# A change to a kernel

A Trainium2 kernel in raw Bass. Each change is traced through the code before it is run; then its result is given, and at the end why.

## The inputs

From the reference program:

~~~python
D_MODEL = 1024
BATCH = 1
SEQ = 512
DEPTH = 4
DEC_BATCH = 8
DEC_SEQ = 4
PAST_LEN = 1024
PAGE_SIZE = 128
N_MIXERS = 3
N_GLA_LAYERS = (DEPTH + 2) // 3
N_DSA_LAYERS = (DEPTH + 1) // 3
N_POOL_LAYERS = DEPTH // 3
RMS_EPS = 1e-6
GLA_HEADS = 4
GLA_KEY_DIM = D_MODEL // 2
GLA_VAL_DIM = D_MODEL
GLA_DK = GLA_KEY_DIM // GLA_HEADS
GLA_DV = GLA_VAL_DIM // GLA_HEADS
GLA_GATE_RANK = 16
GLA_GATE_TAU = 16.0
GLA_CHUNK = 64
GLA_IN = 2 * GLA_KEY_DIM + 2 * GLA_VAL_DIM + GLA_GATE_RANK
DSA_HEAD_DIM = 128
DSA_HEADS = D_MODEL // DSA_HEAD_DIM
DSA_WIDTH = DSA_HEADS * DSA_HEAD_DIM
IDX_HEADS = 4
IDX_DIM = 64
DSA_TOPK = 256
DSA_QBLOCK = 64
DSA_IN = 4 * DSA_WIDTH + IDX_HEADS * IDX_DIM + IDX_DIM + IDX_HEADS
POOL_WINDOWS = (2, 4, 8, 16)
POOL_GROUPS = len(POOL_WINDOWS)
POOL_WIDTH = D_MODEL
POOL_GROUP_WIDTH = POOL_WIDTH // POOL_GROUPS
POOL_STATE = max(POOL_WINDOWS) - 1
kernel_name = 'hybrid_gla_dsa_pool_decode_step'
~~~

The reference program's inputs, by name, type and shape:

~~~text
x_prompt: float32 [1, 512, 1024]
x_sample: float32 [8, 4, 1024]
state_gla: float32 [2, 8, 4, 128, 256]
cache_k: float32 [1, 80, 128, 8, 128]
cache_v: float32 [1, 80, 128, 8, 128]
cache_idx_k: float32 [1, 80, 128, 64]
state_pool: float32 [1, 8, 15, 1024]
page_table: int32 [8, 8]
gla_norm: float32 [2, 1024]
gla_w_in: float32 [2, 1024, 3088]
gla_w_a2: float32 [2, 16, 512]
gla_b_a: float32 [2, 512]
gla_out_norm: float32 [2, 256]
gla_w_out: float32 [2, 1024, 1024]
dsa_norm: float32 [1, 1024]
dsa_w_in: float32 [1, 1024, 4420]
dsa_w_out: float32 [1, 1024, 1024]
pool_norm: float32 [1, 1024]
pool_w_in: float32 [1, 1024, 2048]
pool_w_grp: float32 [1, 4, 256, 256]
pool_scale: float32 [1, 1024]
pool_w_out: float32 [1, 1024, 1024]
final_norm: float32 [1024]
~~~

## The kernel

This version passes the check below. Parts that the changes do not touch are left out, as marked.

~~~python
from contextlib import ExitStack
import concourse.bass as bass
from concourse import mybir
F32 = mybir.dt.float32
F32R = mybir.dt.float32r
BF16 = mybir.dt.bfloat16
I32 = mybir.dt.int32
ALU = mybir.AluOpType
ACT = mybir.ActivationFunctionType
AX = mybir.AxisListType
P = 128
D = 1024
KT = D // P
SEQ, DB, DQ = 512, 8, 4
NS = DB * DQ
NP_T = SEQ // P
TILES = NP_T + 1
SMP = NP_T
TOK = SEQ + NS
HC = TOK // 2
PARTS = ((0, slice(0, HC)), (1, slice(HC, TOK)))
# ... lines 22 to 36 left out
STATE = 15
PADW = 16
# ... lines 39 to 41 left out
RAW, SPARE = 3, 4
EXP_LN = "natural_log_exp_and_others"
KINDS = (0, 1, 2, 0)
def rows(t):
    return NS if t == SMP else P
def cols(t):
    return slice(t * P, t * P + rows(t))
# ... lines 49 to 58 left out
def program(nc, plan, x_prompt, x_sample, state_gla, cache_k, cache_v, cache_idx_k, state_pool, page_table,
# ... lines 60 to 63 left out
    with ExitStack() as ctx:
# ... lines 65 to 70 left out
        def sig(name, *key, also=(), n=1):
            s = semaphore(name)
            count[name] = count.get(name, 0) + n
            for k in (key, ("all",)) + tuple(also):
                plan.value[(name,) + k] = count[name]
            return s, n
        def on(name, *key):
            return semaphore(name), plan.value[(name,) + key] if planned else 1
# ... lines 79 to 100 left out
        XT = sb("XT", [P, KT, TOK])
        pair_at = []
        H = []
# ... lines 104 to 107 left out
        raw = sb("raw", [P, RAW, 2048])
        w_hi = sb("w_hi", [P, 2, 2048], F32R)
        w_lo = sb("w_lo", [P, 2, 2048], F32R)
        spare = at("spare", [P, SPARE, 2048], F32, place["at"] - 2 * size([P, 2, 2048], F32))
        ident = sb("ident", [P, P])
# ... lines 113 to 132 left out
        ost = sb("ost", [P, 5, 20])
        ones = sb("ones", [P, P])
        gains = sb("gains", [P, len(KINDS) + 1, KT])
# ... lines 136 to 143 left out
        sq_sum = sb("sq_sum", [P, TOK])
        sq_new = sb("sq_new", [P, 2, HC])
        sq_end = place["at"]
        sq_junk = at("sq_junk", [P, D], BF16, sq_at + size([P, TOK], F32))
# ... lines 148 to 155 left out
        for L in (0, 3):
# ... lines 157 to 173 left out
        x_in = at("x_in", [P, TILES, D], F32, pair_at[1])
# ... lines 175 to 234 left out
        psum = ctx.enter_context(nc.psum_tensor("psum", [P, NBANK, 512], F32))
        wide = psum[:].rearrange("p b c -> p (b c)")
        items = []
        def f_item(key, w, c0, n, kk=KT):
# ... lines 239 to 244 left out
        for L, kind in enumerate(KINDS):
# ... lines 246 to 259 left out
            elif kind == 1:
# ... lines 261 to 269 left out
                order = []
# ... lines 271 to 297 left out
        index = {it[0]: n for n, it in enumerate(items)}
        weights = [it[0] for it in items if it[4] == "w"]
        pair_of = {key: n for n, key in enumerate(weights)}
        slot, before, held_by = {}, {}, {s: None for s in range(RAW)}
# ... lines 302 to 304 left out
        def spares_of(x):
            return RAW + x, RAW + 2 + x
        def free_from(s, first):
            if held_by[s] is None:
                return -1, s
            return index[first] - 0.5 if s >= RAW and items[index[held_by[s]]][4] == "w" else index[held_by[s]], s
        for n, it in enumerate(items):
            key, choice = it[0], list(range(RAW))
            if it[4] == "V":
                if key == values[0]:
                    held_by.update({s: (dsa_at, "g", 3) for s in range(RAW, RAW + SPARE)})
# ... lines 316 to 319 left out
            slot[key], before[key], held_by[s] = s, held_by[s], key
        last_spare = [[k for k in values if slot[k] in spares_of((first_out + x) % 2)][-1] for x in range(2)]
        def held(s):
            return raw[:, s, :] if s < RAW else spare[:, s - RAW, :]
        def raw_view(key):
            kk, w = items[index[key]][2:4]
            return held(slot[key])[:, 0:kk * w].rearrange("p (k n) -> p k n", k=kk)
        def pair_view(t, key):
            kk, w = items[index[key]][2:4]
            return t[:, pair_of[key] % 2, 0:kk * w].rearrange("p (k n) -> p k n", k=kk)
        def pieces(key):
            kk, w = items[index[key]][2:4]
            n = 4 if w > P else 1
# ... lines 333 to 339 stand in the diff
        block = ctx.enter_context(nc.Block())
        @block.sync
        def _(sp):
            sp.dma_start(ptab[:], page_table.rearrange("(a b) c -> a (b c)", a=1)).then_inc(*sig("page_table", n=16))
            def tokens_in(t):
                src = x_prompt[0, t * P:(t + 1) * P, :] if t < NP_T else x_sample.rearrange("b q d -> (b q) d")
                sp.dma_start(x_in[0:rows(t), t, :], src).then_inc(*sig(f"x_in{t}", n=16))
            def norm_gain(L):
                src = (gla_norm[0], dsa_norm[0], pool_norm[0], gla_norm[1], final_norm)[L]
                sp.dma_start(gains[:, L, :], src.rearrange("(k p) -> p k", p=P), allow_slow_non_contiguous=True)\
                    .then_inc(*sig("gain", L, n=16))
            def small(L):
                j = L // 3
                if KINDS[L] == 0:
                    if j:
                        sp.wait_ge(*on("h_lo", (0, "out"), SMP, 1))
                    sp.dma_start(w_a2[:], gla_w_a2[j]).then_inc(*sig("gla_small", L, 0, n=16))
                    sp.dma_start(b_a[:], gla_b_a[j].rearrange("(h p) -> p h", p=P),
                                 allow_slow_non_contiguous=True).then_inc(*sig("gla_small", L, 1, n=16))
                    sp.dma_start(g_on[:], gla_out_norm[j].partition_broadcast(P)).then_inc(*sig("gla_small", L, n=16))
                if KINDS[L] == 2:
                    sp.dma_start(scale_p[:], pool_scale[j].rearrange("(k p) -> p k", p=P), allow_slow_non_contiguous=True)\
                        .then_inc(*sig("pool_small", n=16))
                    sp.wait_ge(*on("h_lo", (L - 1, "out"), SMP, 1))
                    sp.wait_ge(*on("stores_v", "all"))
                    sp.wait_ge(*on("stores_ik", "all"))
                    for t in range(TILES):
                        sp.wait_ge(*on(f"stores_k{t}", "all"))
                    sp.dma_start(old_rows[:], state_pool[j].rearrange("b r d -> (b r) d"))\
                        .then_inc(*sig("pool_old", n=16))
            def state_load(L, b):
                j = L // 3
                if b >= 3:
                    sp.wait_ge(*on(f"s_stored{b % 3}", L, b - 3))
                elif L:
                    sp.wait_ge(*on("h_lo", (L - 1, "out"), SMP, 1))
                sp.dma_start(s_in[:, b % 3], state_gla[j, b].rearrange("h k v -> k h v"))\
                    .then_inc(*sig(f"s_in{b % 3}", L, b, n=16))
            sp.wait_ge(*on("page_table"))
# ... lines 379 to 386 stand in the diff
                if old is not None:
                    if items[index[old]][4] != "w":
                        sp.wait_ge(*on("pages_used", old))
                    elif s < RAW:
# ... lines 391 to 397 stand in the diff
                        grp, pg, part = key[2] // (2 * NPAGE), key[2] // 2 % NPAGE, key[2] % 2
                        col = (4 * grp + (x if kind == "K" else 2 * part + x)) * NPAGE + pg
                        r = sp.value_load(ptab[0:1, col:col + 1], min_val=0, max_val=cache_k.shape[1] - 1)
                        if kind == "K":
                            page = cache_k[0, bass.ds(r, 1)].rearrange("a p h e -> (a p) (h e)")\
                                [:, part * BLK:(part + 1) * BLK]
                        else:
                            page = cache_v[0, bass.ds(r, 1)].rearrange("a p h e -> (a p) (h e)")
                        sp.dma_start(held(s)[:, x * w:(x + 1) * w], page).then_inc(*sig(f"raw{s}", key, n=16))
                if n == 1:
                    small(0)
                    for x in range(1, len(KINDS) + 1):
                        norm_gain(x)
                if KINDS[L] == 0:
                    for b in {(L, "g", 0): (0, 1, 2), (L, "out", 1): (3, 4), (L, "out", 2): (5, 6),
                              (L, "out", 3): (7,)}.get(key, ()):
                        state_load(L, b)
                if key == (L, "k", 0, 1) and KINDS[L] == 1:
                    sp.wait_ge(*on("proj", ("item", (L - 1, "out", 3))))
                    for col in range(DB * NPAGE):
                        r = sp.value_load(ptab[0:1, col:col + 1], min_val=0, max_val=cache_k.shape[1] - 1)
                        sp.dma_start(idx_pages[:, col, :], cache_idx_k[0, bass.ds(r, 1)].rearrange("a p n -> (a p) n"))\
                            .then_inc(*sig(f"idx_pages{col // (4 * NPAGE)}", n=16))
                if key == (L, "out", 3):
                    if L + 1 < len(KINDS):
                        small(L + 1)
            for t in (1, 3, SMP):
                for half in range(2):
                    sp.wait_ge(*on(f"y_out{half}", t))
                    c = slice(half * BLK, (half + 1) * BLK)
                    if t < NP_T:
                        dst = y_prompt[0, (t - 1) * P:(t + 1) * P, c].rearrange("(t p) d -> p t d", p=P)
                        src = y_out[:, t - 1:t + 1, c]
                    else:
                        dst, src = y_sample.rearrange("b q d -> (b q) d")[:, c], y_out[0:NS, t, c]
                    sp.dma_start(dst, src).then_inc(*sig("stores_y", t, half, n=16))
            for name in ("stores_pool", "stores_v", "stores_ik", "stores_gla", "stores_y"):
                sp.wait_ge(*on(name, "all"))
            for t in range(TILES):
                sp.wait_ge(*on(f"stores_k{t}", "all"))
            for s in range(3):
                sp.wait_ge(*on(f"s_stored{s}", "all"))
        @block.gpsimd
        def _(pool):
# ... lines 442 to 450 left out
            fill(ident[:], 0.0)
            select(ident[:], 1.0, 0, [[-1, P]], 1, ALU.not_equal)
            fill(eps[:], RMS_EPS)
            fill(one[:], 1.0)
            fill(ones[:], 1.0)
# ... lines 456 to 489 left out
            def gates_after(key):
                if KINDS[key[0]] == 1 and key[1] == "g":
                    return [x for x in (key[2] - 1, 3 if key[2] == 3 else -1) if x >= 0]
                return []
            def heads_of_first(L):
                for t in range(TILES):
# ... lines 496 to 504 left out
                                       rstd[:, SEQ:SEQ + 4 * DQ].rearrange("p (b q) -> p b q", b=4), ALU.mult)\
                        .then_inc(*sig("q_heads0", L))
            for n, key in enumerate(weights):
                if n == 2:
                    other_constants()
# ... lines 510 to 516 stand in the diff
                for x in gates_after(key):
                    for k in (2 * x, 2 * x + 1):
                        pool.wait_ge(*on("gate_raw", (key[0], "g", k), 1))
                        pool.tensor_tensor(gate_d[:, k, :], gate_d[:, k, :], rstd[:], ALU.mult)\
                            .then_inc(*sig("gate_mul", key[0], k))
        @block.tensor
        def _(pe):
# ... lines 524 to 535 left out
            def split_in(key, k):
                for x, p in enumerate(pieces(key)):
# ... lines 538 to 543 left out
            def inputs_in():
                for t in range(TILES):
                    pe.wait_ge(*on(f"x_in{t}"))
                    for half in range(2):
                        b = claim(next_bank(), ("xT", t, half), (f"xt{half}", t))
                        for k in range(4):
                            mm = pe.transpose(psum[:, b, k * P:k * P + rows(t)],
                                              x_in[0:rows(t), t, (4 * half + k) * P:(4 * half + k + 1) * P],
                                              ident[0:rows(t), 0:rows(t)])
                        mm.then_inc(*sig("xT", t, half))
# ... lines 554 to 559 stand in the diff
                b = claim(next_bank(banks), ("rstdT", L), ("rstd_tok", L))
                pe.wait_ge(*on("rstd", L, 1))
                for t in range(TILES):
                    mm = pe.matmul(psum[0:rows(t), b, t:t + 1], rstd[0:1, cols(t)], one[0:1, 0:1], start=True, stop=True)
                mm.then_inc(*sig("rstdT", L))
            def last_sums(L):
                b = claim(next_bank(range(3)), ("ss", L), ("ss_mean", L))
                for part in range(2):
                    pe.wait_ge(*on("sq_sum", L, KT - 2, part))
                    pe.wait_ge(*on("sq", L, KT - 1, part))
                pe.matmul(psum[:, b, SMP:TILES], sq_sum[:, 0:P], ones[:, 0:1], start=True, stop=True)
                for t in range(TILES):
                    out = psum[0:rows(t), b, t:t + 1]
                    pe.matmul(out, sq_sum[:, cols(t)], ones[:, 0:1], start=True, stop=False)
                    mm = pe.matmul(out, ss_y[:, cols(t)], ones[:, 0:1], start=False, stop=True)
                mm.then_inc(*sig("ss", L))
# ... lines 576 to 578 left out
            def part_job(name, m, reader_name, banks, lhs, rhs, kk, items_done=(), between=None, ready=None, parts=PARTS):
                for part, c in parts:
# ... lines 581 to 586 left out
                    mm.then_inc(*sig("proj", name, part, also=items_done if part else ()))
                    if between and part == 0:
                        between()
            def h_pair(L):
                hi, lo = H[L % 2]
                return lambda k, c: (hi[:, k, c], lo[:, k, c])
            def f_job(key, jobs, reader_name, banks, between=None, ready=None):
                wh, wl = pair_view(w_hi, key), pair_view(w_lo, key)
# ... lines 595 to 599 left out
                for x, (name, c0, m) in enumerate(jobs):
# ... lines 601 to 603 left out
            def t_job(keys, name, n, reader_name, banks, before_tile=None, ready=None):
                bs, k0 = [], 0
                hi, lo = H[name[0] % 2]
                for x, key in enumerate(keys):
                    wh, wl = pair_view(w_hi, key), pair_view(w_lo, key)
                    kk = items[index[key]][2]
                    for t in range(TILES):
# ... lines 611 to 623 left out
                        if x == len(keys) - 1:
                            mm.then_inc(*sig("proj", (name, t), also=last_t))
# ... lines 626 to 628 left out
            def out_proj(L, between=None):
# ... lines 630 to 637 left out
                def turn_blocks(x):
# ... lines 639 to 641 left out
                    for t in range(TILES):
# ... lines 643 to 645 left out
                        for y in range(2):
                            o = (x % 2) * HALF + y * P
                            mm = pe.transpose(psum[0:rows(t), b, o:o + P], x_gain[:, 2 * x + y, cols(t)], ident[:])
                        if x % 2:
                            mm.then_inc(*sig("yT", t, x // 2))
                order = blocks(L + 1)
                used = [m // 2 for m, _ in order]
                for i, (m, part) in enumerate(order):
                    x, key = m // 2, (L, "out", m // 2)
                    wh, wl = pair_view(w_hi, key), pair_view(w_lo, key)
                    done = x not in used[i + 1:]
                    def first(k, part, x=x, key=key, new=used.index(x) == i, ask=m == 0 or KINDS[L] == 2 and x == 0):
# ... lines 658 to 662 left out
                    part_job((L, "out", m), P, "resid", (next_bank(range(3) if last or between and i < 2 else range(NBANK)),),
                             lambda k: (wh[:, k, y * P:(y + 1) * P], wl[:, k, y * P:(y + 1) * P]), h_pair(L), KT,
                             ((("item", key),),) if done else (), None,
                             first, (PARTS[part],))
# ... lines 667 to 673 left out
            def out_transposes(L, t, half):
                pe.wait_ge(*on("o_norm", L, t))
                b = claim(next_bank(range(3, NBANK)), ("oT", L, t, half), ("oT_read", L, t, half))
                if t == SMP:
                    for x in range(2):
                        mm = pe.transpose(psum[:, b, x * P:(x + 1) * P], v_s[:, x * P:(x + 1) * P], ident[:])
                else:
                    for k in range(4):
                        kt = 4 * half + k
                        mm = pe.transpose(psum[:, b, k * P:(k + 1) * P], v_g[:, t, kt * P:(kt + 1) * P], ident[:])
                mm.then_inc(*sig("oT", L, t, half))
# ... lines 685 to 693 stand in the diff
                f_job((L, "a"), [((L, "a"), 0, RANK)], "a", range(NBANK))
                pe.wait_ge(*on("a", (L, "a"), 1))
                pe.wait_ge(*on("gla_small", L))
                bs = claim(next_bank(), ("z", L, "s"), ("z_read", L, "s"))
                for h in range(GH):
# ... lines 699 to 706 left out
                def turn_k():
                    pe.wait_ge(*on("k_gated", (L, "k", GH - 1), 1))
                    for t in range(TILES):
                        b = claim(next_bank(), ("kT", L, t), ("k_tok", L, t))
                        for h in range(GH):
                            mm = pe.transpose(psum[0:rows(t), b, h * P:(h + 1) * P], kg[:, h, cols(t)], ident[:])
# ... lines 713 to 717 left out
                def band(h):
                    return slice(h * NS, (h + 1) * NS)
                def gate_job(n):
                    m, part = n // 2, n % 2
                    key, y = (L, "g", m // 2), m % 2
                    wh, wl = pair_view(w_hi, key), pair_view(w_lo, key)
                    if n % 4 == 0:
                        pe.wait_ge(*on("split", key))
                    part_job((L, "g", m), P, "gate_dve", ((4, 5, 6, 6)[n % 4],),
                             lambda k: (wh[:, k, y * P:(y + 1) * P], wl[:, k, y * P:(y + 1) * P]), h_pair(L), KT,
                             ((("item", key),),) if n % 4 == 3 else (), parts=(PARTS[part],))
                def attend(t):
                    claim(6, ("att", L, t), ("att_m", L, t))
                    for h in range(GH):
                        mm = pe.matmul(psum[:, 6, h * P:(h + 1) * P], kg[:, h, cols(t)], qg[:, h, cols(t)],
# ... lines 733 to 764 left out
                def sequence(b):
# ... lines 766 to 775 left out
                    mm.then_inc(*sig("o", L, SMP, b, also=(((L, SMP),) if b == DB - 1 else ())))
# ... lines 777 to 811 left out
            def dsa(L):
# ... lines 813 to 842 left out
                for i, (c, b) in enumerate(steps):
# ... lines 844 to 851 left out
                    mm.then_inc(*sig("idx_s", L, c, b, also=(((L, c),) if b == DB - 1 else ())))
# ... lines 853 to 878 left out
                def project(f):
# ... lines 880 to 884 left out
                    if name == "v":
# ... lines 886 to 890 left out
                        mm.then_inc(*sig("proj", (key, x), also=((("item", key),),) if x == TILES - 1 else ()))
# ... lines 892 to 896 left out
                def turn_keys(u):
                    s = slot[(L, "K", u)]
                    pe.wait_ge(*on(f"raw{s}", (L, "K", u)))
                    for bl in range(4):
# ... lines 901 to 904 left out
                        mm.then_inc(*sig("pages_used", L, "kT", u, bl, also=(((L, "K", u),),) if bl == 3 else ()))
# ... lines 906 to 983 left out
                def value_page(grp, pg):
# ... lines 985 to 989 left out
                    for key in keys:
                        pe.wait_ge(*on(f"raw{slot[key]}", key))
# ... lines 992 to 997 left out
                    mm.then_inc(*sig("pages_used", keys[0], also=((keys[1],),)))
# ... lines 999 to 1029 left out
            def pooling(L):
# ... lines 1031 to 1046 left out
                for part, m in ((0, STATE), (1, NS)):
                    for half in range(2):
                        b = claim(next_bank(), ("rowsT", L, part, half), ("pool_rows", L, part, half))
                        for k in range(4):
                            kt = 4 * half + k
                            src = u_p[:, kt, PADW + SEQ - STATE:] if part == 0 else u_new[:, kt, :]
                            mm = pe.transpose(psum[0:m, b, k * P:(k + 1) * P], src, ident[:])
# ... lines 1054 to 1056 left out
                wh, wl = pair_view(w_hi, key), pair_view(w_lo, key)
# ... lines 1058 to 1068 left out
            inputs_in()
            for L, kind in enumerate(KINDS):
                (gla, dsa, pooling)[kind](L)
        @block.scalar
        def _(act):
            def copy(out, in_, scale=1.0):
                return act.activation(out, in_, ACT.Copy, scale=scale)
# ... lines 1076 to 1079 left out
            def split_hi(n):
                key = weights[n]
                act.wait_ge(*on(f"raw{slot[key]}", key))
                if key in ((dsa_at, "out", 0), (dsa_at, "out", 1)):
                    act.wait_ge(*on("pages_used", last_spare[key[2]]))
                if n >= 2:
                    act.wait_ge(*on("proj", ("item", weights[n - 2])))
                kk = items[index[key]][2]
# ... lines 1088 to 1109 stand in the diff
                    else:
                        copy(x_gain[:, m, c], XT[:, m, c], gains[:, L, m:m + 1]).then_inc(*sig("x_gain", m, part))
                    if m == KT - 1 and L == len(KINDS):
                        act.activation(ss_y[:, c], XT[:, m, c], ACT.Square).then_inc(*sig("sq", L, m, part))
                    elif m == 0:
                        act.activation(sq_sum[:, c], XT[:, m, c], ACT.Square).then_inc(*sig("sq", L, m, part))
                    else:
                        if i >= 2 and blocks(L)[i - 2][0]:
                            act.wait_ge(*on("sq_sum", L, *blocks(L)[i - 2]))
# ... lines 1119 to 1125 stand in the diff
                            act.wait_ge(*on("yT", t, 0))
                            copy(y_out[0:rows(t), t, 0:BLK], psum[0:rows(t), 3 + t, :]).then_inc(*sig("y_raw", t))
            def norm(L):
                for part, c in PARTS:
                    act.wait_ge(*on("ss_mean", L, part))
                    act.activation(ss_y[:, c], ss_mean[:, c], ACT.Ln).then_inc(*sig("rstd_ln", L, part))
                    act.wait_ge(*on("rstd_ln", L, part))
                    act.activation(ss_y[:, c], ss_y[:, c], ACT.Exp, scale=-0.5).then_inc(*sig("rstd_y", L, part))
            def rstd_rows(L):
                act.wait_ge(*on("rstdT", L))
                b = bank_of("rstdT", L)
                copy(rstd_tok[:, 0:NP_T], psum[:, b, 0:NP_T]).then_inc(*sig("rstd_tok", L, 0))
                copy(rstd_tok[0:NS, SMP:TILES], psum[0:NS, b, SMP:TILES]).then_inc(*sig("rstd_tok", L))
                act.wait_ge(*on("rstd_tok", L))
            def out_hi(L, t, half, tmp):
                act.wait_ge(*on("oT_read", L, t, half))
                n, k = rows(t), slice(0, KT) if t == SMP else slice(4 * half, 4 * half + 4)
                copy(H[L % 2][0][:, k, cols(t)],
                     tmp[:, 0:(k.stop - k.start) * n].rearrange("p (k t) -> p k t", k=k.stop - k.start))\
                    .then_inc(*sig("h_hi", (L, "out"), t, half))
            def f_out(name, out, mark, fn=ACT.Copy, sample=None):
                m = out.shape[0]
                pieces = [(0, slice(0, HC), out[:, 0:HC])]
                if sample is None:
                    pieces += [(1, slice(0, HC), out[:, HC:TOK])]
                else:
                    pieces += [(1, slice(0, SEQ - HC), out[:, HC:SEQ]), (1, slice(SEQ - HC, HC), sample)]
                for part, c, dst in pieces:
                    act.wait_ge(*on("proj", name, part))
                    act.activation(dst, psum[0:m, bank_of("proj", name, part), c], fn).then_inc(*sig(mark, name, part))
            def t_out(name, t, out, mark):
                act.wait_ge(*on("proj", (name, t)))
                copy(out, psum[0:rows(t), bank_of("proj", name, t), 0:out.shape[-1]], rstd_tok[0:rows(t), t:t + 1])\
# ... lines 1159 to 1162 left out
            def gla(L):
# ... lines 1164 to 1170 left out
                def v_rows(n):
# ... lines 1172 to 1174 left out
                    for x in range(2):
                        h = 2 * n + x
                        copy(v_s[h * NS:(h + 1) * NS, :],
                             psum[0:NS, bank_of("proj", (L, "v", n), SMP), x * GDV:(x + 1) * GDV],
                             rstd_tok[0:NS, SMP:TILES]).then_inc(*sig("v", (L, "v", n), SMP))
# ... lines 1180 to 1207 left out
                for t in range(NP_T):
                    act.wait_ge(*on("kT", L, t))
                    copy(k_tok[:, t, :], psum[:, bank_of("kT", L, t), :]).then_inc(*sig("k_tok", L, t))
# ... lines 1211 to 1216 left out
                def decay(c):
                    act.wait_ge(*on("s_sum", L, c))
                    for h in range(GH):
                        now = s_now[:, (c + 1) % 4, h * GDV:(h + 1) * GDV]
                        copy(now, now, fac[:, h, c:c + 1]).then_inc(*sig("s_now", L, c + 1))
                def squares(t):
                    act.wait_ge(*on("o_out", L, t))
                    if t == SMP:
                        act.wait_ge(*on("o_sq", L, NP_T - 1))
                        act.activation(sq_junk[:, 0:GDV], v_s[:], ACT.Square, accum_out=ost[:, 0, 16:17])\
                            .then_inc(*sig("o_sq", L, t))
                        return
                    if t:
                        act.wait_ge(*on("o_sq", L, t - 1))
                    for h in range(GH):
                        act.activation(sq_junk[:, h * GDV:(h + 1) * GDV], v_g[:, t, h * GDV:(h + 1) * GDV], ACT.Square,
                                       accum_out=ost[:, 0, 4 * t + h:4 * t + h + 1]).then_inc(*sig("o_sq", L, t))
# ... lines 1234 to 1241 left out
                def root(c, key):
                    act.wait_ge(*on("o_sq", L, key))
# ... lines 1244 to 1273 left out
            def dsa(L):
# ... lines 1275 to 1284 left out
                copy(ikw[0:NS, SMP, :], psum[0:NS, bank_of("ikwT", L, 1), 0:ID + IH]).then_inc(*sig("ikw", L, 1))
# ... lines 1286 to 1301 left out
                def k_rows(n):
                    for t in range(TILES):
# ... lines 1304 to 1310 left out
                        act.dma_start(dst.rearrange("t h e -> t (h e)")[:, n * BLK:(n + 1) * BLK],
                                      k_st[0:rows(t), t, :]).then_inc(*sig(f"stores_k{t}", n, n=16))
# ... lines 1313 to 1329 left out
                def k_turned(n):
                    for t in range(TILES):
                        act.wait_ge(*on("dkT", L, n, t))
                        src = psum[:, bank_of("dkT", L, n, t), :].rearrange("p (h t) -> p h t", h=4)[:, :, 0:rows(t)]
                        dst = k_d[:, 4 * n:4 * n + 4, cols(t)] if t < NP_T else ks_d[:, 4 * n:4 * n + 4, :]
                        copy(dst, src).then_inc(*sig("k_d", L, n, t))
# ... lines 1336 to 1361 left out
                def scores_out(u):
# ... lines 1363 to 1368 left out
                    if pg == NPAGE - 1:
                        act.wait_ge(*on("key_scores", L, "new", grp))
                        copy(p_s[grp][:, PAST:KEYS], psum[:, 6, 0:NS]).then_inc(*sig("page_scores", L, grp, NPAGE))
# ... lines 1372 to 1398 left out
                def sample_exp(grp):
                    act.wait_ge(*on("s_shift", L, "sample", grp))
                    act.activation(p_s[grp][:], p_s[grp][:], ACT.Exp, bias=ast[:, 3 + grp, 1:2], scale=HD ** -0.5,
                                   accum_out=ast[:, 3 + grp, 2:3]).then_inc(*sig("p_exp", L, "sample", grp))
                def probs_out(grp):
                    for x in range(3):
# ... lines 1405 to 1408 left out
                        else:
                            copy(ptn_s[:], psum[0:NS, x, 0:P]).then_inc(*sig("pt_s", L, grp, x))
                def rows_out(grp):
                    act.wait_ge(*on("Os", L, grp))
                    copy(p_s[grp][:, 0:BLK], psum[:, 6, :]).then_inc(*sig("o_full0", L, grp))
# ... lines 1414 to 1421 left out
                def branch_hi(m):
                    t, h = units[4 * m]
                    act.wait_ge(*on("oT_read", L, t, h // 4))
                    copy(H[L % 2][0][:, h:h + 4, cols(t)], tmp_d[:].rearrange("p (k t) -> p k t", k=4))\
                        .then_inc(*sig("h_hi", (L, "out"), t, h // 4))
# ... lines 1427 to 1431 left out
                for n in range(len(units) + 4):
# ... lines 1433 to 1436 left out
                    if n < len(units):
# ... lines 1438 to 1440 left out
                        act.activation(x, x, ACT.Exp, bias=ast[:, n % 3, 1:2], scale=score_scale[:, 0, t:t + 1],
                                       accum_out=ast[:, n % 3, 2:3]).then_inc(*sig("p_exp", L, n))
# ... lines 1443 to 1450 left out
                copy(H[L % 2][0][:, :, SEQ:TOK], tmp_d2[:].rearrange("p (h t) -> p h t", h=DH))\
                    .then_inc(*sig("h_hi", (L, "out"), SMP, 1))
                split_hi(pair_of[(L, "out", 1)])
                next_input(L + 1)
            def pooling(L):
# ... lines 1456 to 1458 left out
                for half in range(2):
                    act.wait_ge(*on("oldP", L, half))
                    src = psum[:, bank_of("oldP", L, half), :].rearrange("p (k r) -> p k r", k=4)
                    for k in range(4):
                        copy(u_s[:, 4 * half + k, :, 1:PADW],
                             src[:, k, 0:DB * STATE].rearrange("p (b r) -> p b r", b=DB))\
                            .then_inc(*sig("u_old", L, half))
                for n in range(2 * KT):
                    if n % 2 and n < KT:
                        after_item(L, "u", n // 2)
                    if n < KT:
                        act.wait_ge(*on("u", (L, "u", n), 1))
                        copy(u_s[:, n, :, PADW:], u_new[:, n, :].rearrange("p (b q) -> p b q", b=DB))\
                            .then_inc(*sig("u_placed", L, n))
                    if 2 <= n < KT + 2:
                        act.wait_ge(*on("d_tmp", L, n - 2))
                        copy(d_hi[:, n - 2, :], d_tmp[n % 2][:]).then_inc(*sig("d_hi", L, n - 2))
# ... lines 1476 to 1480 left out
                for part, m in ((0, STATE), (1, NS)):
                    for half in range(2):
                        act.wait_ge(*on("rowsT", L, part, half))
                        copy(new_rows[0:m, part, half * BLK:(half + 1) * BLK],
# ... lines 1485 to 1491 left out
                    .then_inc(*sig("stores_pool", 2, n=16))
                for k in range(KT):
                    act.wait_ge(*on("y_read", (L, "y", k), 1))
                    copy(H[L % 2][0][:, k, :], d_tmp[k % 2][:]).then_inc(*sig("y_hi", L, k))
                after_item(L, "grp")
# ... lines 1497 to 1506 stand in the diff
            act.wait_ge(*on("ss_mean", L))
            act.activation(ost[:, 2, 0:TILES], ost[:, 1, 0:TILES], ACT.Ln).then_inc(*sig("rstd_ln", L))
            act.wait_ge(*on("rstd_ln", L))
            act.activation(ost[:, 3, 0:TILES], ost[:, 2, 0:TILES], ACT.Exp, scale=-0.5).then_inc(*sig("rstd_y", L))
            act.wait_ge(*on("rstd", L))
            for t in range(TILES):
                act.wait_ge(*on("yT", t, 1))
                copy(y_out[0:rows(t), t, BLK:D], psum[0:rows(t), 3 + t, :], ost[0:rows(t), 4, t:t + 1])\
                    .then_inc(*sig("y_out1", t))
        @block.vector
        def _(dve):
            def link(ins, name="vec_chain"):
                ins.then_inc(*sig(name, count.get(name, 0)))
                dve.wait_ge(semaphore(name), count[name])
            def refine(m, sq, y, a, b, out, n_inv, key, last_key):
                link(dve.tensor_scalar(m, sq, n_inv, RMS_EPS, ALU.mult, ALU.add))
                dve.wait_ge(*on("rstd_y", *key))
                link(dve.tensor_tensor(a, y, m, ALU.mult))
# ... lines 1525 to 1532 stand in the diff
                        .then_inc(*sig("xt0", t))
            def input_lo(L, m, part):
                c = PARTS[part][1]
                if L < len(KINDS):
                    hi, lo = H[L % 2]
                    dve.wait_ge(*on("h_hi", (L, "in"), m, part))
# ... lines 1539 to 1545 stand in the diff
                    dve.tensor_tensor(sq_sum[:, c], sq_sum[:, c], sq_new[:, blocks(L).index((m, part)) % 2, :], ALU.add)\
                        .then_inc(*sig("sq_sum", L, m, part))
            def norm(L):
                for part, c in PARTS:
                    dve.wait_ge(*on("ss", L, part))
                    dve.tensor_scalar(ss_mean[:, c], psum[:, bank_of("ss", L, part), 0:HC], 1.0 / D, RMS_EPS,
                                      ALU.mult, ALU.add).then_inc(*sig("ss_mean", L, part))
                for part, c in PARTS:
                    dve.wait_ge(*on("rstd_y", L, part))
                    link(dve.tensor_tensor(sq_sum[:, c], ss_y[:, c], ss_y[:, c], ALU.mult))
                    link(dve.scalar_tensor_tensor(out=sq_sum[:, c], in0=sq_sum[:, c], scalar=-0.5, in1=ss_mean[:, c],
                                                  op0=ALU.mult, op1=ALU.mult))
                    dve.scalar_tensor_tensor(out=rstd[:, c], in0=sq_sum[:, c], scalar=1.5, in1=ss_y[:, c],
                                             op0=ALU.add, op1=ALU.mult).then_inc(*sig("rstd", L, part))
                dve.wait_ge(*on("rstd", L, 1))
            def f_scaled(name, out, mark, sample=None):
                m = out.shape[0]
                pieces = [(0, slice(0, HC), out[:, 0:HC], slice(0, HC))]
                if sample is None:
                    pieces += [(1, slice(0, HC), out[:, HC:TOK], slice(HC, TOK))]
                else:
                    pieces += [(1, slice(0, SEQ - HC), out[:, HC:SEQ], slice(HC, SEQ)),
                               (1, slice(SEQ - HC, HC), sample, slice(SEQ, TOK))]
                for part, c, dst, r in pieces:
# ... lines 1570 to 1572 left out
            def resid(L):
                order = blocks(L + 1)
                for i, (m, part) in enumerate(order):
                    c = PARTS[part][1]
                    name = (L, "out", m)
                    dve.wait_ge(*on("proj", name, part))
                    dve.tensor_tensor(XT[:, m, c], psum[:, bank_of("proj", name, part), 0:HC], XT[:, m, c], ALU.add)\
                        .then_inc(*sig("resid", name, part))
                    if i:
                        input_lo(L + 1, *order[i - 1])
                input_lo(L + 1, *order[-1])
            def out_lo(L, t, half, tmp):
                k = slice(4 * half, 4 * half + 4)
                dve.wait_ge(*on("h_hi", (L, "out"), t, half))
                hi, lo = H[L % 2]
                dve.tensor_tensor(lo[:, k, cols(t)], tmp.rearrange("p (k t) -> p k t", k=4),
                                  hi[:, k, cols(t)].bitcast(F32), ALU.subtract)\
                    .then_inc(*sig("h_lo", (L, "out"), t, half))
            def gla(L):
# ... lines 1592 to 1630 left out
                dve.tensor_copy(fac[:, :, NCH:], kg[:, :, SEQ:TOK].rearrange("p h (b q) -> p h b q", b=DB)[:, :, :, DQ - 1])\
                    .then_inc(*sig("fac", L, also=()))
# ... lines 1633 to 1657 left out
                def add_state(c):
# ... lines 1659 to 1661 left out
                    src = wide[:, c % 2 * D:c % 2 * D + D]
                    dst = s_now[:, (c + 1) % 4, :]
                    if c == 0:
                        dve.tensor_copy(dst, src).then_inc(*sig("s_sum", L, c))
                    else:
                        dve.wait_ge(*on("s_now", L, c))
                        dve.tensor_tensor(dst, src, s_now[:, c % 4, :], ALU.add).then_inc(*sig("s_sum", L, c))
# ... lines 1669 to 1693 left out
                def root(c, key):
                    dve.wait_ge(*on("o_sq", L, key))
# ... lines 1696 to 1750 left out
                def gated(t, half, tmp):
                    dve.wait_ge(*on("oT", L, t, half))
                    dve.wait_ge(*on("gate", L, 4 * half + 3))
                    src = psum[:, bank_of("oT", L, t, half), :]
# ... lines 1755 to 1763 left out
                def low(i):
# ... lines 1765 to 1767 left out
                    dve.wait_ge(*on("h_hi", (L, "out"), t, half))
# ... lines 1769 to 1785 left out
            def dsa(L):
# ... lines 1787 to 1826 left out
                for c, w in enumerate((BLK, BLK, NS)):
                    dve.wait_ge(*on("score_mm", L, c))
                    src = psum[0:NS, bank_of("score_s", L, c), 0:w]
                    dst = score_s[:, c * BLK:c * BLK + w]
                    if c < 2:
                        dve.tensor_copy(dst, src).then_inc(*sig("score_s", L, c))
                    else:
                        dve.tensor_tensor(dst, src, future_s[:], ALU.add).then_inc(*sig("score_s", L, c))
# ... lines 1835 to 1904 left out
                def branch(m):
# ... lines 1906 to 1910 left out
                    dve.tensor_tensor(tmp_d[:].rearrange("p (k t) -> p k t", k=4),
                                      psum[:, 4 + m % 2, :].rearrange("p (k t) -> p k t", k=4),
                                      gate_d[:, h:h + 4, cols(t)], ALU.mult).then_inc(*sig("oT_read", L, t, h // 4))
# ... lines 1914 to 1928 left out
                dve.wait_ge(*on("h_hi", (L, "out"), SMP, 1))
# ... lines 1930 to 1934 left out
            def pooling(L):
# ... lines 1936 to 1943 left out
                for k in range(KT):
# ... lines 1945 to 1952 left out
                    src, src_s = u_p[:, k, :], u_s[:, k]
                    for i in range(grp + 1):
                        s = 1 << i
                        dst, dst_s = win[:, i % 2, :], win_s[:, i % 2]
                        dve.tensor_tensor(dst[:, 2 * s - 1:], src[:, 2 * s - 1:], src[:, s - 1:PADW + SEQ - s],
# ... lines 1958 to 1960 left out
                        src, src_s = dst, dst_s
                    if k >= 2:
                        dve.wait_ge(*on("d_lo", L, k - 2))
                    dve.scalar_tensor_tensor(out=tmp[:, 0:SEQ], in0=src[:, PADW:], scalar=1.0 / w,
                                             in1=u_p[:, k, PADW:], op0=ALU.mult, op1=ALU.subtract)\
                        .then_inc(*sig("vec_chain", count.get("vec_chain", 0)))
                    dve.tensor_tensor(small_d[:, 0:w - 1], src[:, PADW:PADW + w - 1], inv_cnt[:, 0:w - 1], ALU.mult)\
# ... lines 1968 to 1981 left out
                for k in range(KT):
# ... lines 1983 to 1985 left out
                    for part, c in PARTS:
# ... lines 1987 to 1991 left out
                    for done in ([k - 1] if k else []) + ([k] if k == KT - 1 else []):
                        dve.wait_ge(*on("y_hi", L, done))
                        dve.tensor_tensor(lo[:, done, :], d_tmp[done % 2][:], hi[:, done, :].bitcast(F32),
                                          ALU.subtract)\
                            .then_inc(*sig("h_lo", L, "y", done,
# ... lines 1997 to 2005 stand in the diff
            L = len(KINDS)
            m, a, y, out = [ost[:, x, 0:TILES] for x in (1, 2, 3, 4)]
            dve.wait_ge(*on("ss", L))
            dve.tensor_scalar(m, psum[:, bank_of("ss", L), 0:TILES], 1.0 / D, RMS_EPS, ALU.mult, ALU.add)\
                .then_inc(*sig("ss_mean", L))
# ... lines 2011 to 2016 left out
            for t in range(TILES):
                x = y_out[0:rows(t), t, 0:BLK]
                dve.wait_ge(*on("y_raw", t))
                dve.tensor_scalar(x, x, ost[0:rows(t), 4, t:t + 1], None, ALU.mult).then_inc(*sig("y_out0", t))
# ... lines 2021 to 2026 left out
def kernel(**inputs):
# ... lines 2028 to 2033 left out
    for _ in range(2):
        nc = _bacc.Bacc("TRN2", target_bir_lowering=False, num_devices=1, dynamic_dma_scratch_size=1024)
        args = [nc.dram_tensor(n, a.shape, _mybir.dt.from_np(a.dtype), kind="ExternalInput").ap()
                for n, a in arrays.items()]
        outs = [nc.dram_tensor(f"out_{i}_dram", shape, _mybir.dt.float32, kind="ExternalOutput").ap()
                for i, shape in enumerate(_OUTS)]
# ... lines 2040 to 2042 left out
~~~

## The check

Each version is built for the chip and then run in the instruction-level simulator with its race detector on. The run must end, and the outputs must be finite and agree with the reference within bounds. A version can fail by a data race, a semaphore race, a deadlock, NaN or inf, wrong values, a read of memory that it has not written, or a refusal by the build. The simulator fills memory that was never written with NaN and refuses most reads of bytes that still belong to an earlier tile. The race detector takes semaphore waits and drains, with what follows from them, as order. Queue order serves between TensorE's matmuls and transposes, except in the row-tile case below; on another engine it does not order a compute instruction's write after an earlier compute instruction's read, whatever the distance. It also counts as data races, when nothing orders them, two engines on one PSUM bank and 32-partition quadrant, reads included; two matmuls from different row tiles of one tiling mode into one bank and quadrant; and two Pool instructions in which different Q7 cores both read or both write the same 16 partitions, the cores being counted from each operand's start partition. A wait on an engine's compute instruction covers its earlier compute instructions. Most reads of SBUF or PSUM bytes last written under another tensor's name are refused, padding included.

## Change 1, to the kernel above

~~~diff
--- before.py
+++ after.py
@@ -333,7 +333,7 @@
             return [slice(x * kk // n, (x + 1) * kk // n) for x in range(n)]
         def blocks(L):
             if L == 0:
-                return [(m, part) for part in range(2) for m in range(KT)]
+                return [(4 * mh + m, part) for mh in range(2) for part in range(2) for m in range(4)]
             first = {0: [(0, 0), (1, 0), (2, 0), (0, 1), (1, 1), (2, 1)], 1: [(0, 0), (1, 0), (0, 1), (1, 1)],
                      2: []}[KINDS[L - 1]]
             return first + [x for x in ((m, part) for m in range(KT) for part in range(2)) if x not in first]
@@ -379,8 +379,6 @@
             for t in range(3):
                 tokens_in(t)
             norm_gain(0)
-            for t in range(3, TILES):
-                tokens_in(t)
             for n, (key, src, kk, w, kind) in enumerate(items):
                 L = key[0]
                 s, old = slot[key], before[key]
@@ -391,7 +389,13 @@
                         sp.wait_ge(*on("split", old))
                     else:
                         sp.wait_ge(*on("proj", ("item", old)))
-                if kind == "w":
+                if n == 0:
+                    for half in range(2):
+                        k = slice(2 * half, 2 * half + 2)
+                        sp.dma_start(raw_view(key)[:, k], src[:, k]).then_inc(*sig(f"raw{s}", key, half, also=((key,),), n=16))
+                    for t in range(3, TILES):
+                        tokens_in(t)
+                elif kind == "w":
                     sp.dma_start(raw_view(key), src).then_inc(*sig(f"raw{s}", key, n=16))
                 else:
                     for x in range(kk):
@@ -510,7 +514,7 @@
                 if key == (dsa_at, "v", 1):
                     heads_of_first(dsa_at)
                 for x, k in enumerate(pieces(key)):
-                    pool.wait_ge(*on("split_hi", key, x * 2 // len(pieces(key))))
+                    pool.wait_ge(*on("split_hi", key, x * 2 // len(pieces(key)) if n else ("k", x)))
                     pool.tensor_tensor(pair_view(w_lo, key)[:, k], raw_view(key)[:, k],
                                        pair_view(w_hi, key)[:, k].bitcast(F32), ALU.subtract)\
                         .then_inc(*sig("split", key, x, also=((key,),) if k.stop == items[index[key]][2] else ()))
@@ -554,6 +558,15 @@
             def sums(L, banks=range(NBANK)):
                 for part, c in PARTS:
                     b = claim(next_bank(banks), ("ss", L, part), ("ss_mean", L, part))
+                    if L == 0:
+                        pe.wait_ge(*on("sq_diag", SMP))
+                        for t in range(TILES):
+                            o, e = max(c.start, t * P), min(c.stop, t * P + rows(t))
+                            if o < e:
+                                mm = pe.matmul(psum[:, b, o - c.start:e - c.start], ones[0:rows(t), :],
+                                               sq_sum[0:rows(t), o:e], start=True, stop=True)
+                        mm.then_inc(*sig("ss", L, part))
+                        continue
                     pe.wait_ge(*on("sq_sum", L, KT - 1, part))
                     pe.matmul(psum[:, b, 0:HC], ones[:], sq_sum[:, c], start=True, stop=True).then_inc(*sig("ss", L, part))
             def turn_rstd(L, banks=range(NBANK)):
@@ -685,9 +698,9 @@
             def gla(L):
                 qg, kg, k_tok, soft, att_g, q_seq, a_t, tmp_og, mid, fac, k_s, k_seq, att_s = GLA[L]
                 def norm_ahead(x, t):
-                    if (x, t) == (0, SMP):
+                    if (x, t) == ((0, SMP) if L else (1, 0)):
                         sums(L, (5, 6))
-                    if (x, t) == (1, 3):
+                    if (x, t) == ((1, 3) if L else (1, SMP)):
                         turn_rstd(L, (7,))
                 t_job([(L, "v", 0, kh) for kh in range(2)], (L, "v", 0), BLK, "v", range(5), norm_ahead,
                       lambda k, t: wait_in(L, k, ((0,), (0,), (0, 1), (1,), (1,))[t]))
@@ -1088,22 +1101,37 @@
                 for half in range(2) if len(pieces(key)) > 1 else (0,):
                     k = slice(half * kk // 2, (half + 1) * kk // 2) if len(pieces(key)) > 1 else slice(0, kk)
                     copy(pair_view(w_hi, key)[:, k], raw_view(key)[:, k]).then_inc(*sig("split_hi", key, half))
+            def first_split():
+                key = weights[0]
+                for k in range(4):
+                    act.wait_ge(*on(f"raw{slot[key]}", key, k // 2))
+                    copy(pair_view(w_hi, key)[:, k], raw_view(key)[:, k])\
+                        .then_inc(*sig("split_hi", key, ("k", k), also=((key, k // 2),)))
+            def token_squares():
+                for t in range(TILES):
+                    if t:
+                        act.wait_ge(*on("o_sq", "x", t - 1))
+                    act.activation(sq_junk[0:rows(t), :], x_in[0:rows(t), t, :], ACT.Square,
+                                   accum_out=ost[0:rows(t), 0, t:t + 1]).then_inc(*sig("o_sq", "x", t))
             def after_item(*key):
                 if pair_of[key] + 2 < len(weights):
                     split_hi(pair_of[key] + 2)
-            def inputs_in():
-                for t in range(TILES):
+            def inputs_in(tiles):
+                for t in tiles:
                     act.wait_ge(*on("xT", t, 1))
                     copy(XT[:, 4:8, cols(t)], psum[:, bank_of("xT", t, 1), :].rearrange("p (k t) -> p k t", k=4)[:, :, 0:rows(t)])\
                         .then_inc(*sig("xt1", t))
+            def first_input(blocks_now):
+                act.wait_ge(*on("gain", 0))
+                for m, part in blocks_now:
+                    act.wait_ge(*on(f"xt{m // 4}", (2, SMP)[part]))
+                    copy(H[0][0][:, m, PARTS[part][1]], XT[:, m, PARTS[part][1]], gains[:, 0, m:m + 1])\
+                        .then_inc(*sig("h_hi", (0, "in"), m, part))
             def next_input(L):
                 order = [m // 2 for m, _ in blocks(L)]
                 for i, (m, part) in enumerate(blocks(L)):
                     c = PARTS[part][1]
-                    if L:
-                        act.wait_ge(*on("resid", (L - 1, "out", m), part))
-                    else:
-                        act.wait_ge(*on(f"xt{m // 4}", (2, SMP)[part]))
+                    act.wait_ge(*on("resid", (L - 1, "out", m), part))
                     act.wait_ge(*on("gain", L))
                     if L < len(KINDS):
                         copy(H[L % 2][0][:, m, c], XT[:, m, c], gains[:, L, m:m + 1]).then_inc(*sig("h_hi", (L, "in"), m, part))
@@ -1119,7 +1147,7 @@
                         elif i >= 4 and blocks(L)[i - 4][0]:
                             act.wait_ge(*on("sq_sum", L, *blocks(L)[i - 4]))
                         act.activation(sq_new[:, i % 2, :], XT[:, m, c], ACT.Square).then_inc(*sig("sq", L, m, part))
-                    if L and m // 2 not in order[i + 1:]:
+                    if m // 2 not in order[i + 1:]:
                         after_item(L - 1, "out", m // 2)
                     if (m, part) == (KT - 2, 0) and L == len(KINDS):
                         for t in range(TILES):
@@ -1497,10 +1525,15 @@
                 next_input(L + 1)
             act.preload_act_table_set(EXP_LN)
             act.wait_ge(*on("const", "first"))
-            inputs_in()
-            split_hi(0)
-            next_input(0)
+            inputs_in(range(3))
+            first_input(blocks(0)[0:4])
+            first_split()
+            inputs_in(range(3, TILES))
+            first_input(blocks(0)[4:8])
             split_hi(1)
+            first_input(blocks(0)[8:12])
+            token_squares()
+            first_input(blocks(0)[12:16])
             for L, kind in enumerate(KINDS):
                 (gla, dsa, pooling)[kind](L)
             L = len(KINDS)
@@ -1525,8 +1558,8 @@
                 link(dve.tensor_tensor(a, a, y, ALU.mult))
                 link(dve.tensor_scalar(b, a, -0.5, 1.5, ALU.mult, ALU.add))
                 link(dve.tensor_tensor(out, y, b, ALU.mult))
-            def inputs_in():
-                for t in range(TILES):
+            def inputs_in(tiles):
+                for t in tiles:
                     dve.wait_ge(*on("xT", t, 0))
                     dve.tensor_copy(XT[:, 0:4, cols(t)],
                                     psum[:, bank_of("xT", t, 0), :].rearrange("p (k t) -> p k t", k=4)[:, :, 0:rows(t)])\
@@ -1539,7 +1572,7 @@
                     dve.scalar_tensor_tensor(out=lo[:, m, c], in0=XT[:, m, c], scalar=gains[:, L, m:m + 1],
                                              in1=hi[:, m, c].bitcast(F32), op0=ALU.mult, op1=ALU.subtract)\
                         .then_inc(*sig("h_lo", (L, "in"), m, part))
-                if m and (m < KT - 1 or L < len(KINDS)):
+                if L and m and (m < KT - 1 or L < len(KINDS)):
                     dve.wait_ge(*on("sq", L, m, part))
                     if m > 1:
                         dve.wait_ge(*on("sq_sum", L, m - 1, part))
@@ -1997,9 +2030,16 @@
                                            also=[((L, "out"), t, 1) for t in range(TILES)] if done == KT - 1 else ()))
                 resid(L)
             dve.wait_ge(*on("const", "first"))
-            inputs_in()
+            inputs_in(range(3))
             dve.wait_ge(*on("gain", 0))
-            for m, part in blocks(0):
+            for i, (m, part) in enumerate(blocks(0)):
+                if i == 4:
+                    inputs_in(range(3, TILES))
+                if i == 12:
+                    for t in range(TILES):
+                        dve.wait_ge(*on("o_sq", "x", t))
+                        dve.tensor_scalar(sq_sum[0:rows(t), cols(t)], ident[0:rows(t), 0:rows(t)],
+                                          ost[0:rows(t), 0, t:t + 1], None, ALU.mult).then_inc(*sig("sq_diag", t))
                 input_lo(0, m, part)
             for L, kind in enumerate(KINDS):
                 (gla, dsa, pooling)[kind](L)
~~~

### Trace

1. The diff, hunk by hunk.
- `blocks(0)` order: from part-major over 8 m to (m 0-3, part 0), (0-3, 1), (4-7, 0), (4-7, 1).
- sync: `tokens_in(3)` and `tokens_in(4)` move behind item 0; item 0 loads in two DMAs (k 0:2, 2:4) on `raw{s}`, keys (key, 0), (key, 1), plus alias (key).
- pool: for n == 0 waits on `split_hi` key ("k", x).
- tensor: `sums(0)` becomes diagonal matmuls from `sq_sum`, after `sq_diag` SMP; `norm_ahead` points move for L = 0.
- scalar: `first_split`, `token_squares`, `inputs_in(tiles)`, `first_input`; `next_input` loses its L = 0 arm; the main order is new.
- vector: `inputs_in(tiles)`, no `sq_sum` accumulation for L = 0, diagonals into `sq_sum` at i == 12.

2. `blocks(0)` by hand: mh=0, part 0 gives (0,0)..(3,0), indices 0-3; part 1 gives 4-7; then (4,0)..(7,0) at 8-11 and (4..7,1) at 12-15. `first_input` slices [0:4], [4:8], [8:12], [12:16] cover all 16 once. Vector enumerates the same list. Other uses of `blocks(L)` have `blocks(L + 1)`, so index 0 has only these. Part 0 is columns 0..271 (HC = 544/2 = 272), tiles 0, 1, 2; part 1 is 272..543, tiles 2, 3, 4. The wait `(2, SMP)[part]` matches on both halves.

3. Item 0 loads. `sig` increments count by 16 per DMA: first gives (key,0)=16, second (key,1)=32, and alias (key,)=... `also=((key,),)` gives plan key `(name,) + (key,)`, the same form as `on(f"raw{s}", key)`. The last assignment wins: 32. Can the two DMAs meet the wait at 16 by mixed increments? Both are in flight on one semaphore. The first could have 10 of 16 engines done and the second 6, so `raw0 >= 16` passes with part of the first half absent. The Trainium skill's DMA page states exactly this: two in-flight DMAs sharing a semaphore make an intermediate wait unsound; one semaphore per in-flight slot is needed. Does anything separate the two? The loop body is `sp.dma_start(...).then_inc(...)` twice, with no `sp.wait_ge` between.

4. Who waits on 16? `first_split`: k = 0: `act.wait_ge(*on(f"raw{slot[key]}", key, 0 // 2))`, value 16; k = 1: 16; k = 2, 3: 32. Then `copy(pair_view(w_hi, key)[:, k], raw_view(key)[:, k])` reads k = 0 of raw. With the wait at 16 while both DMAs may be outstanding, different increments can meet it. Is the full value of 16 the first use of this semaphore? `held_by` starts as None for RAW slots; item 0 is the first on its slot, so count begins at 0.

5. Does the ACT queue order close this indirectly? Before `first_split` comes `inputs_in(range(3))`, waiting on `xT` of tiles 0-2, and `first_input(blocks(0)[0:4])`, waiting on `gain` 0. Those DMAs were issued earlier on the queue. DMA completion is not FIFO anyway, so nothing there holds the second weight DMA back or shows the first landed. The question of precedent: do other printed uses put several DMAs on one semaphore with an intermediate wait? `gla_small` L,0 and L,1 carry keys of 16 and 32 of 48, but the printed wait is `on("gla_small", L)`, the last. `idx_pages{...}` has no key, so its plan is the final count. The K/V pages: `sig(f"raw{s}", key)` for x in range(kk), each overwriting the same key, so the wait is on the total. `gain` L: separate keys L, one semaphore name "gain": `sig("gain", L, n=16)` with `norm_gain(0)` issued first, then `norm_gain(1..4)` issued at n == 1. `on("gain", 0)` waits for 16 while the count goes to 80.

6. Is `gain` thus a precedent? `norm_gain(0)` goes early; `norm_gain(1)` is issued at n == 1 with no printed wait by sp on gain 0. The waits on 16 (ACT, DVE) could be met by gain 1's increments in the same way, and the passing kernel has that. Likewise `on("gain", 1)` is 32 with gains 2..4 in flight together. So the passing kernel already contains intermediate waits over in-flight DMAs on one semaphore from one queue. `gla_small` L = 0 then L = 3 is separated by a wait. So the checker evidently accepts such waits when the DMAs are issued from one queue in order, or a left-out `semaphore(name)` gives separate handling. Lines 65 to 70 define `semaphore` and are not printed; it takes only the name, so one handle per name. The passing check for `gain` stands on printed lines, and the new pair has the same shape: same queue, same semaphore, value 16 then 32. On silicon the hazard is real; for the check the `gain` evidence points the other way. `x_in{t}` uses a name per tile, `s_in{b % 3}` per slot, and `stores_pool` 2 seems to be waited in total.

7. Pool for n = 0. `pieces(key)`: kk = 4 (the halves 0:2, 2:4, and `t_job` halves kh), w = 512 > P, n = 4, so pieces are single k. Each waits on ("k", x), signalled per copy k. `on` key form: `("split_hi", key, ("k", x))` matches. `copy` with [:, k] for integer k is a [P, 512] view, legal. `also=((key, k // 2),)` preserves halves 0 and 1 as values 2 and 4. Pool reads of raw are covered by ACT's copy having waited on the load: semaphore order follows transitively if the load wait holds.

8. `sync` slot waits: item 0 has `old` None. `tokens_in(3)` within n == 0 still precedes item 1, with names `x_in3`, `x_in4`. PE `inputs_in` waits per tile. No cycle: sp needs nothing from ACT before n = 3.

9. Bank cycle. PE transposes 5 tiles x 2 halves = 10 claims over the banks (NBANK being 8). Claims 9 and 10 (tile 4) need the release `xt0`/`xt1` of tile 0, done in `inputs_in(range(3))`. ACT then does `first_input` [0:4], needing xt0 of tile 2 from DVE and gain 0, then `first_split`, then tiles 3, 4. DVE: tiles 0-2, gain, blocks 0-3 (needs `h_hi` from ACT), then tiles 3, 4. ACT's next block (0,1) needs xt0 SMP, served by DVE at i == 4. DVE blocks 8-11 (m 4-7, part 0) need `h_hi`, after `split_hi(1)`; this waits only for raw of item 1. DVE at i = 12 needs `o_sq` x 0..4, from `token_squares`, which ACT runs before [12:16]. No cycle.

10. Does `input_lo` read XT rows 4-7, written by ACT, safely? It waits on `h_hi`, which ACT issued after waiting on `xt1`. DVE covered through ACT's observation. For m < 4 DVE wrote XT itself and ACT waited `xt0` before `h_hi`, so the read-after-write is covered too.

11. `token_squares`: `x_in` [P, 5, 1024] F32 is at `pair_at[1]`, under H pair 1. `sq_junk` is [P, 1024] BF16 (2048 B) at `sq_at + size([P, TOK], F32)`, above `sq_sum` (2176 B) if `sq_at` is the start of `sq_sum`; `sq_new` [P,2,272] has 2176 B, so it fits and does not meet `sq_sum`. Write-after-write on `sq_junk` is closed by `o_sq` t-1. `ost` columns 0..4 of row 0 are distinct. Accumulating 1024 squares in the free direction gives per-token sums in a [rows, 1] column.

12. Later `o_sq` in gla writes `ost[:, 0, 0:...]`: DVE reads of x columns precede via `sq_diag` → PE `sums` → `ss_mean` → norm, and ACT waits on `ss_mean`. `squares(0)` skips its wait on an earlier square, yet `sq_junk` was last written by x 4, which DVE saw before `sq_diag`; ACT's `norm` wait reaches it. Closed.

13. Diagonals: `ident * ost column` on [128,128] and [32,32]; columns 0..543 all written. `ident` is set by pool; DVE waited `const first`. In `sums(0)`, part 0: tiles o..e = 0-128, 128-256, 256-272; part 1: 272-384, 384-512, 512-544. For tile 2 part 1, rhs rows 0:128, columns 272:384, and ones^T·diag gives the sum per token on all 128 output partitions. Tile 4 contracts 32 rows: lhsT `ones[0:32, :]`, full values in rows 0:32. Each matmul has `start=True` on disjoint columns of one bank; start clears bits, not data. A 128-row then a 32-row matmul: tile 4 is a row tile of (32) while tile 3 is 128 rows; both write one bank. The rule concerns different row tiles of one tiling mode; here both begin at row 0, so it does not apply. `ones` ready: the 128-wide `ones` fill precedes other constants; PE sees it through `sq_diag` only if DVE's `const first` covers `ones`. The count is in left-out lines; the old L = 0 sum also used `ones`.

14. `norm_ahead` (1, 0): sums takes banks 5, 6 before tile 0 of the second key; turn_rstd at (1, SMP) takes bank 7 and waits `rstd` 1. DVE and ACT reach `norm` after their inputs; `t_job` holds banks 0-4. PE waits for `sq_diag`, which follows DVE blocks 0-11 and needs nothing from t_job. No cycle: the first key's tiles waited only k 0-3. `wait_in(0, k, ...)` for part 0 uses `h_lo` values; its body is left out, keyed by m, part, and the plan gives the increasing count in the new order.

15. `sq_sum` in DVE `norm` is overwritten after `rstd_y`; PE's part 1 reads end at `ss` 1, waited before the second loop. Closed.

16. Weighing: the only fault candidate is the shared semaphore with a wait at 16 while a second DMA may post. Per the skill's rule it is genuine, and the detector counts "a wait that different increments can meet". Against it stands `gain`, whose `on("gain", 0)` wait is 16; there item 0's and item 1's loads separate the issues in time only, and by n == 1 nothing orders the later ones after the first's completion. The values 32 to 80 of the four back-to-back gains are waited at layers 1 to 4 one by one, which the passing kernel survives. The riskiest new access is the ACT copy of `raw_view(key)[:, 0]`, resting on that wait. However, layers 1-4 waits come long after all gains have landed, whereas here the wait at 16 can be live while both loads are outstanding; a detector judging by order rather than by timing would have refused `gain` already. A pass is the likelier forecast, with the semaphore race as the alternative.

Verdict before the run: it passes the check (chance of passing: 66 in 100).

### Result

The version failed with a semaphore race.

~~~text
SemaphoreRace: DVE (I-16831) waits for semaphore $104 gain >= 16, which can be met by SP (I-177) (incremented it to 16) and also by SP (I-189) (incremented it to 80): on hardware the wait may pass after either.
~~~

## Trying a fix

Step 6 found this: I-177 is `norm_gain(0)`, reaching 16, I-189 `norm_gain(4)`, reaching 80; DVE waits for 16. `inputs_in(range(3))` removed the preceding tile 3 and 4 waits. Steps 3 and 4 hold the same slip. Both need separate counts on existing semaphores, since no new ones fit.

~~~diff
--- before.py
+++ after.py
@@ -348,5 +348,5 @@
                 src = (gla_norm[0], dsa_norm[0], pool_norm[0], gla_norm[1], final_norm)[L]
                 sp.dma_start(gains[:, L, :], src.rearrange("(k p) -> p k", p=P), allow_slow_non_contiguous=True)\
-                    .then_inc(*sig("gain", L, n=16))
+                    .then_inc(*(sig("gain", L, n=16) if L else sig("page_table", "gain", n=16)))
             def small(L):
                 j = L // 3
@@ -393,5 +393,6 @@
                     for half in range(2):
                         k = slice(2 * half, 2 * half + 2)
-                        sp.dma_start(raw_view(key)[:, k], src[:, k]).then_inc(*sig(f"raw{s}", key, half, also=((key,),), n=16))
+                        sp.dma_start(raw_view(key)[:, k], src[:, k])\
+                            .then_inc(*(sig(f"raw{s}", key, n=16) if half else sig("pool_old", "first", n=16)))
                     for t in range(3, TILES):
                         tokens_in(t)
@@ -1105,5 +1106,5 @@
                 key = weights[0]
                 for k in range(4):
-                    act.wait_ge(*on(f"raw{slot[key]}", key, k // 2))
+                    act.wait_ge(*(on(f"raw{slot[key]}", key) if k // 2 else on("pool_old", "first")))
                     copy(pair_view(w_hi, key)[:, k], raw_view(key)[:, k])\
                         .then_inc(*sig("split_hi", key, ("k", k), also=((key, k // 2),)))
@@ -1123,5 +1124,5 @@
                         .then_inc(*sig("xt1", t))
             def first_input(blocks_now):
-                act.wait_ge(*on("gain", 0))
+                act.wait_ge(*on("page_table", "gain"))
                 for m, part in blocks_now:
                     act.wait_ge(*on(f"xt{m // 4}", (2, SMP)[part]))
@@ -2032,5 +2033,5 @@
             dve.wait_ge(*on("const", "first"))
             inputs_in(range(3))
-            dve.wait_ge(*on("gain", 0))
+            dve.wait_ge(*on("page_table", "gain"))
             for i, (m, part) in enumerate(blocks(0)):
                 if i == 4:
~~~

SP waits for `page_table` at 16 before gain 0 raises it to 32, and nothing raises it later. The first weight half takes `pool_old` to 16; its next increment stands behind SP's layer 2 waits. The second half alone takes `raw0` to 16. No semaphore is added. A left-out wait on gain 0 would lose its key, and the new squares may hide a second fault, but both seem less likely than a pass. Chance of passing: 77 in 100.

The patched version passed the check.

The pass confirms that the `gain` race is gone; the weight halves' race was never reported, so no run tests that hunk alone, and nothing was run on a chip. The patch cures both without added order. "Both need separate counts" is too strong: an SP wait for gain 0 before the later gains would also serve it. "No new ones fit" and item 0's `raw0` rest on left-out lines. Gains 1 to 4 still share `gain`. ACT reaches its waits on them only after waits on weight loads that SP issued later, and the check accepted them.

## Why change 1 failed

The deciding rule is the message's own: a wait is unsafe when a different increment can meet it. An uncounted increment is harmless if it is ordered after the wait or after the increments that the wait counted. The later gains had neither order. The Trainium skill's DMA page gives the hardware side: two DMAs in flight on one semaphore can fill a count together. Before the change, DVE's wait stood behind tiles 3 and 4, issued after gain 0. Likely the checker took their arrival as proof.

The trace in hindsight. Step 6 went wrong. It saw the hazard, then used `gain` as evidence that the checker accepts the shape: "the passing kernel already contains intermediate waits". It assumed that whatever protected the old wait survived the change.

`tokens_in(t)` for tiles 3 and 4 moved behind item 0, and DVE's `inputs_in()` became `inputs_in(range(3))` ahead of the wait. A list of what DVE had waited for before and after would have shown that every transfer issued after `norm_gain(0)` had dropped out. ACT's `first_input` now waits in the same position. Step 8 recorded the move of the loads and asked only about cycles; step 16 repeated the error.

Steps 3 and 4 named a second fault, the shared `raw{s}` with an intermediate wait. By the DMA page it is real, though no message reported it. The patched version puts the two halves on different semaphores.

To carry over. When a change moves a wait on a semaphore shared by several DMAs, or moves the loads around it, list what the waiting engine already knew before and after. Where nothing else shows the waiting engine that the counted DMA has landed, hold the later DMAs back until the wait has passed or the earlier one is complete, or give the early DMA a semaphore on which nothing else is in flight.
